# A change to a kernel

A Trainium2 kernel in raw Bass. Each change is traced through the code before it is run; then its result is given, and at the end why.

## The inputs

From the reference program:

~~~python
D_MODEL = 1024
BATCH = 1
SEQ = 128
DEPTH = 2
DEC_BATCH = 1
DEC_SEQ = 512
PAST_LEN = 256
GRID_W = 64
HEAD_DIM = 64
MIX_WIDTH = D_MODEL
GROUP_WIDTH = MIX_WIDTH // 4
GROUP_HEADS = GROUP_WIDTH // HEAD_DIM
GLA_HEADS = GROUP_HEADS
GLA_LOWRANK = 16
GLA_TAU = 16.0
GLA_CHUNK = 64
SWA_HEADS = GROUP_HEADS
SWA_KV_HEADS = 2
SWA_WINDOW = 128
SWA_BLOCK = 128
NA_HEADS = GROUP_HEADS
NA_KH = 8
NA_KW = 16
GDN_HEADS = GROUP_HEADS
GDN_CONV = 3
GDN_CHUNK = 64
D_FF = 2816
N_EXPERTS = 8
TOP_K = 2
D_FF_EXPERT = 1024
N_DENSE = (DEPTH + 1) // 2
N_MOE = DEPTH // 2
ROPE_BASE = 10000.0
CTX_BLOCK = 128
EPS = 1e-6
NEG_INF = -1e30
SWA_KV_WIDTH = SWA_KV_HEADS * HEAD_DIM
IN_SPLITS = [GROUP_WIDTH] * 4 + [GLA_LOWRANK] * 2 + [GROUP_WIDTH, SWA_KV_WIDTH, SWA_KV_WIDTH] + [GROUP_WIDTH] * 3 + [GROUP_WIDTH] * 4 + [GDN_HEADS] * 4
IN_COLS = sum(IN_SPLITS)
kernel_name = 'hybrid_parallel_heads_diffusion_step'
~~~

The reference program's inputs, by name, type and shape:

~~~text
x_prompt: float32 [1, 128, 1024]
x_sample: float32 [1, 512, 1024]
cache_swa_k: float32 [1, 2, 2, 256, 64]
cache_swa_v: float32 [1, 2, 2, 256, 64]
cache_na_k: float32 [1, 2, 4, 256, 64]
cache_na_v: float32 [1, 2, 4, 256, 64]
state_gla: float32 [1, 2, 2, 4, 64, 64]
state_gdn: float32 [1, 2, 2, 4, 64, 64]
c: float32 [1, 1024]
c_ctx: float32 [1024]
w_mod: float32 [2, 1024, 6144]
b_mod: float32 [2, 6144]
norm1_g: float32 [2, 1024]
norm2_g: float32 [2, 1024]
w_in: float32 [2, 1024, 3376]
w_out: float32 [2, 1024, 1024]
gla_wup: float32 [2, 2, 16, 256]
gla_bup: float32 [2, 2, 256]
gla_onorm: float32 [2, 64]
swa_qnorm: float32 [2, 64]
swa_knorm: float32 [2, 64]
swa_sink: float32 [2, 4]
na_qnorm: float32 [2, 64]
na_knorm: float32 [2, 64]
na_rpb: float32 [2, 4, 15, 31]
gdn_conv: float32 [2, 3, 768]
gdn_alog: float32 [2, 2, 4]
gdn_dtbias: float32 [2, 2, 4]
gdn_onorm: float32 [2, 64]
ffn_w1: float32 [1, 1024, 2816]
ffn_w3: float32 [1, 1024, 2816]
ffn_w2: float32 [1, 2816, 1024]
moe_router: float32 [1, 1024, 8]
moe_w1: float32 [1, 8, 1024, 1024]
moe_w3: float32 [1, 8, 1024, 1024]
moe_w2: float32 [1, 8, 1024, 1024]
~~~

## The kernel

This version passes the check below. Parts that the changes do not touch are left out, as marked.

~~~python
from contextlib import ExitStack
import numpy as np
import concourse.bass as bass
from concourse import mybir
F32 = mybir.dt.float32
BF16 = mybir.dt.bfloat16
F16 = mybir.dt.float16
ALU = mybir.AluOpType
ACT = mybir.ActivationFunctionType
AX = mybir.AxisListType
P = 128
D = 1024
KT = D // P
NP_TOK, NS_TOK = 128, 512
T = NP_TOK + NS_TOK
STREAMS = ((0, NP_TOK), (NP_TOK, T))
PIECES = ((0, 512), (512, T))
DEPTH = 2
L = 64
# ... lines 20 to 25 left out
SLOT = KT * WCOL
NSLOT = 4
W_SCALE = 512.0
N_MOD, N_IN, N_OUT = 6 * D // WCOL, 12, D // WCOL
DENSE_ITEMS = FF // WCOL
EXPERT_ITEMS = 4
CAP = 128
# ... lines 33 to 37 left out
AQ, AK, AV, AR, SQ, SK, NQ, NK, DQ, DK, DV, DR, SMALL = 0, 2, 4, 6, 8, 10, 11, 13, 15, 17, 19, 21, 23
NBLK = 24
R_BETA, R_DEC = 32, (64, 96)
C_N1, C_N2, C_BMOD, C_BUP, C_AON, C_SQN, C_SKN, C_SINK, C_NQN, C_NKN, C_CONV, C_ALOG, C_DTB, C_DON, C_EPS, C_ONE, \
    C_ZERO = 0, 8, 16, 64, 68, 69, 70, 71, 75, 76, 77, 95, 96, 97, 98, 99, 100
NPAR = 101
OA, OB, OC, OD = 0, 2, 4, 6
def build(nc, A):
    with ExitStack() as ctx:
        def sb(name, shape, dt=F32):
            return ctx.enter_context(nc.sbuf_tensor(name, shape, dt))
        def sem(name):
            return ctx.enter_context(nc.semaphore(name))
        xT = sb("xT", [P, KT, T])
        hT = sb("hT", [P, KT, T])
        pj = sb("pj", [P, NBLK, T])
        vtok = sb("vtok", [P, 5, V_COLS])
        scan = sb("scan", [P, 8, T])
        ring = sb("ring", [P, NSLOT, SLOT])
        work = sb("work", [P, 20, 256])
        ident = sb("ident", [P, P])
# ... lines 59 to 63 left out
        incl = sb("incl", [P, 2, 2, L], BF16)
        lvl = sb("lvl", [P, 6, 2, 2, L], BF16)
# ... lines 66 to 70 left out
        st_d = [sb(f"st_d{s}", [P, 2, 2, L]) for s in range(2)]
        par = sb("par", [P, DEPTH, NPAR])
# ... lines 73 to 75 left out
        s1 = sb("s1", [P, 2, KT, 2])
        cols = sb("cols", [P, 32])
# ... lines 78 to 80 left out
        before = sb("before", [P, P], BF16)
        tokid = sb("tokid", [P, 5], F16)
        block_expert = sb("block_expert", [P, BLOCKS], mybir.dt.int32)
        ps = ctx.enter_context(nc.psum_tensor("ps", [P, 8 * 512], F32))
        cossin = scan[:, 6:8, 0:NS_TOK]
        cE = hT[:, :, 0:2]
        wk = work[:, :, :].rearrange("p a b -> p (a b)")
# ... lines 88 to 94 left out
        def bank(n, w=512):
            return ps[:, n * 512:n * 512 + w]
        def halves(region, n):
            return region.bitcast(F16)[:, 0:n], region.bitcast(F16)[:, n:2 * n]
        def split_slot(phase, n):
            at = (wk[:, 0:SLOT], wk[:, SLOT:2 * SLOT], scr[:, 0:SLOT], scr[:, SLOT:2 * SLOT])
# ... lines 101 to 122 left out
        names = """front_sq front_sum front_r decay_ready decay_read decay_in decay_ln blocks_ready ht_ready
            m_high m_used m_done s_ready e_ready t_ready hd_high hd_low xt_ready xg_high xg_low
            y_free y_stored oh_ready tab_mm tab_ready xk_mm xk_free diag_ready rt_logits rt_shift rt_exp rt_chosen
            rt_rank slots_ready hrow_copied hrow_stored y_scaled y_summed c_padded row_in row_exp row_scanned
            spread_ready spread_free_v spread_free_a conv_sq conv_sum conv_r ssq_in ssq_out rstd_ready
# ... lines 128 to 138 stand in the diff
        def meet(who, eng):
            met[who] += 1
            eng.drain().then_inc(meeting, 1)
            eng.wait_ge(meeting, 3 * met[who])
# ... lines 143 to 166 left out
        def moe_pool(pool):
            def gather(b):
# ... lines 169 to 173 left out
                pool.indirect_dma_start(out=xin(b), out_offset=None, in_=hrows,
                                        in_offset=bass.IndirectOffsetOnAxis(ap=tab[:, b:b + 1], axis=0)).then_inc(
# ... lines 176 to 215 left out
        def sigmoid(act, l, out, x, scale=1.0):
            zero, one = par[:, l, C_ZERO:C_ZERO + 1], par[:, l, C_ONE:C_ONE + 1]
# ... lines 218 to 297 left out
        def norm_act(act, call, l, early):
# ... lines 299 to 304 left out
            nc.scalar.activation(rstd, rstd, ACT.Exp, bias=par[:, l, C_ZERO:C_ZERO + 1],
                                 scale=-0.5).then_inc(S["rstd_ready"], 1)
            for k in range(1, KT, 2):
                act.wait_ge(S["normed_v"], call * (KT // 2) + k // 2 + 1)
                for s, (a, b) in enumerate(STREAMS):
                    nc.scalar.activation(hT[:, k, a:b], hT[:, k, a:b], ACT.Identity,
                                         bias=mod[:, 24 * w + k, s:s + 1], scale=s1[:, w, k, s:s + 1])
# ... lines 312 to 341 left out
            def split(i):
                if i >= N_IN + 2:
                    return
                if who == "act":
                    if i >= 2:
                        act_wait = l * N_PROD + 2 * (i - 1)
                        eng.wait_ge(S["prod_ready"], act_wait)
                    split_hi(eng, "mix", base_in[l] + i)
                else:
                    split_lo(eng, "mix", base_in[l] + i)
# ... lines 352 to 480 left out
        def chunks(i, s, ahead=0):
            off, n = STEPS[s]
            return (i * L + (off + ahead * L), i * (-L) + (off + (n - 1 - ahead) * L))
        spare = pj[:, 0:8, :].rearrange("p a b -> p (a b)")[:, 4 * 16 * L:4 * 16 * L + 2 * 256].rearrange(
            "p (n c) -> p n c", n=2)
        def buf(i):
            return work[:, i, :] if i < 20 else spare[:, i - 20, :]
        def w4(i):
            return buf(i).rearrange("p (d g c) -> p d g c", d=2, g=2)
        def pd(d, b, j=0):
            o = (4 * d + b) * 512 + P * j
            return ps[:, o:o + P].rearrange("p (g c) -> p g c", g=2)
        def wd(i, d):
            return buf(i)[:, P * d:P * d + P]
        def fd(d, b, j=0, n=1):
            o = (4 * d + b) * 512 + P * j
            return ps[:, o:o + P * n]
        def units(d):
            for g in range(2):
                for p in range(2):
                    yield g, slice(64 * p, 64 * p + 64)
        A_E1, A_E2, A_QD, A_KI, A_KE, A_VS, A_AM, A_KES, A_VTOK, A_QN = range(10)
        def gla_front_act(act, l, s, it, i, ahead):
            zero = par[:, l, C_ZERO:C_ZERO + 1]
# ... lines 505 to 509 left out
        def gla_front_dve(dve, l, s, it, i, ahead):
            for d, t in enumerate(chunks(i, s, ahead)):
                q, k, v = (pj[:, b:b + 2, bass.ds(t, L)] for b in (AQ, AK, AV))
                last = L - 1 if d == 0 else 0
# ... lines 514 to 527 left out
        def gla_dve(dve, l, s, it, i, front):
            ts = chunks(i, s)
# ... lines 530 to 534 left out
                nc.vector.tensor_copy(wd(A_VTOK, d), fd(d, 0, 1)).then_inc(S["gla_evac_v"][d], 1)
            dve.drain()
            front()
            for d, t in enumerate(ts):
                st = st_a[s][:, d]
# ... lines 540 to 544 left out
                nc.vector.tensor_tensor(st, st, pd(d, 2, 1), ALU.add).then_inc(S["gla_done"][d], 1)
        def waited(pe, out):
            nc.tensor.matmul(out, incl[:].rearrange("p d g c -> p (d g c)")[:, 0:P], incl[:, 0, 0, :],
                             start=True, stop=True)
        def corner(d, b):
            o = (4 * d + b) * 512 + 448
            return ps[:, o:o + L]
# ... lines 552 to 573 left out
        def loop_pipelined(eng, l, front, step):
            for s, (_, n) in enumerate(STEPS):
                first = l * 10 + (0 if s == 0 else STEPS[0][1])
                front(s, first, 0, 0)
                with eng.Fori(0, n - 1) as i:
                    step(s, i + first, i, True)
                step(s, first + n - 1, n - 1, False)
# ... lines 581 to 616 left out
        def row(n):
            return pj[:, n, :]
        def conv_dve(dve, l):
# ... lines 620 to 650 left out
            def spread(n):
                dve.wait_ge(S["spread_ready"], 2 * l + n + 1)
                for j in range(0, 4, 2):
                    nc.vector.tensor_copy(scan[:, 4 - 4 * n + j, :], pair(j)).then_inc(S["spread_free_v"], 1)
# ... lines 655 to 657 left out
            nc.vector.scalar_tensor_tensor(z, z, 0.0, row(1), ALU.max, ALU.add)
            dve.drain()
            nc.vector.tensor_scalar(z, z, row(3)[:, 0:1], -1.0, ALU.mult, ALU.mult)
            dve.drain()
            scan_chunks(row(4), z, 0, 64, 96)
            scan_chunks(row(4), z, 1, 96, 128)
            dve.drain().then_inc(S["row_scanned"], 1)
            silu(0)
            spread(0)
# ... lines 667 to 672 stand in the diff
                    x = pj[:, DQ + b, :]
                    nc.vector.scalar_tensor_tensor(x, x, L ** -0.5 if q == 0 else 1.0, tmp(b), ALU.mult, ALU.mult)
# ... lines 675 to 677 left out
        def conv_pe(pe, l):
            for n, (r, rows_, src) in enumerate(((R_BETA, 8, row(2)), (None, 4, row(4)))):
                pe.wait_ge(S["row_exp" if n == 0 else "row_scanned"], l + 1)
                if n:
                    pe.wait_ge(S["spread_free_v"], 4 * l + 2)
                    pe.wait_ge(S["spread_free_a"], 4 * l + 2)
                for j in range(4):
                    r0 = R_DEC[j // 2] if r is None else r
                    for a, b in PIECES:
                        mm = nc.tensor.matmul(pair(j)[:, a:b], sel[r0:r0 + rows_, j, :], src[r0:r0 + rows_, a:b],
                                              start=True, stop=True)
# ... lines 689 to 695 stand in the diff
                        mm = nc.tensor.matmul(pair(b)[:, p0:p1], blk[:, :], tmp(b)[:, p0:p1], start=True, stop=True)
                mm.then_inc(S["conv_sum"], 1)
            meet("pe", pe)
        def conv_act(act, l):
            zero, one = par[:, l, C_ZERO:C_ZERO + 1], par[:, l, C_ONE:C_ONE + 1]
            def spread(n):
                act.wait_ge(S["spread_ready"], 2 * l + n + 1)
                for j in range(1, 4, 2):
                    nc.scalar.copy(scan[:, 4 - 4 * n + j, :], pair(j)).then_inc(S["spread_free_a"], 1)
            act.wait_ge(S["row_in"], l + 1)
            nc.scalar.activation(row(1), row(1), ACT.Exp, bias=zero)
            nc.scalar.activation(row(3)[:, 0:1], par[:, l, C_ALOG:C_ALOG + 1], ACT.Exp, bias=zero, scale=1.0)
            sigmoid(act, l, row(2), pj[:, SMALL, :])
            nc.scalar.activation(row(1), row(1), ACT.Ln, bias=one, scale=1.0)
            act.drain().then_inc(S["row_exp"], 1)
            for q in range(3):
                act.wait_ge(S["conv_ready"], 3 * l + q + 1)
                if q == 2:
                    act.wait_ge(S["conv_sq"], 2 * l + 1)
                sigmoid(act, l, CONV_E[q], wk[:, 2 * q * T:(2 * q + 2) * T]).then_inc(S["conv_exp"], 1)
# ... lines 716 to 721 stand in the diff
                    nc.scalar.activation(tmp(b), pair(b), ACT.Ln, bias=par[:, l, C_EPS:C_EPS + 1], scale=1.0)
                act.drain()
# ... lines 724 to 926 stand in the diff
                    for h in range(4):
                        if kind == "B":
                            p, q, k, o, c, vc = h // 2, SQ + h % 2, SK, OB + h % 2, 0, L * (h // 2)
                            loc = [0] if t == 0 else list(range(max(1, t - 1), min(4, t + 1) + 1))
                        else:
                            p, q, k, o, c, vc = h % 2, NQ + h // 2, NK + h // 2, OC + h // 2, 1 + h // 2, P + L * h
                            loc = [0] if t == 0 else [1, 2, 3, 4]
                        yield dict(t=t, kind=kind, h=h, hs=slice(64 * p, 64 * p + 64), q=q, k=k, o=o, c=c, vc=vc,
# ... lines 935 to 937 left out
        def lbuf(u):
            return wk[:, (u % 3) * 800:(u % 3) * 800 + 800]
# ... lines 940 to 950 left out
                mm = nc.tensor.matmul(bank(b + 1)[:, 0:PAST], q, ck[x["hs"], x["c"], :], start=True, stop=True)
# ... lines 952 to 960 left out
                mm = nc.tensor.matmul(bank(6 + u % 2)[x["hs"], 0:P], v, ptbuf(u)[:, j * P:(j + 1) * P],
                                      start=(j == 0), stop=(j == len(vs) - 1))
# ... lines 963 to 982 left out
        def attn_dve(dve, l):
# ... lines 984 to 990 left out
            def logits(u):
# ... lines 992 to 1002 left out
                else:
                    t = x["t"] - 1
                    bias = rpb[:, x["h"], 7 - 2 * t:15 - 2 * t, :].rearrange("p m c -> p (m c)")
# ... lines 1006 to 1079 left out
        def residual(d, src, g):
            for s, (a, b) in enumerate(STREAMS):
                ins = nc.vector.scalar_tensor_tensor(xT[:, d, a:b], src[:, a:b], mod[:, g + d, s:s + 1],
# ... lines 1083 to 1157 left out
            def copy(g):
                act.wait_ge(S["ht_ready"], g + 1)
                nc.scalar.copy(htok[:, g // 2, 512 * (g % 2):512 * (g % 2) + 512], bank(1 + g % 7)).then_inc(S["hrow_copied"], 1)
# ... lines 1161 to 1521 left out
                nc.vector.tensor_tensor(lo[:, c, :], e, hi[:, c, :], ALU.subtract).then_inc(S["hid_ready"], 1)
# ... lines 1523 to 1527 left out
        def ffn(up, down, split):
# ... lines 1529 to 1532 left out
            for i in range(DENSE_ITEMS):
                q, more = 4 + 12 * i, i + 2 < DENSE_ITEMS
# ... lines 1535 to 1554 left out
        def ffn_act(act, l):
            def split(n, after):
                if after is not None:
                    act.wait_ge(S["f_ready"], after)
                split_hi(act, "ffn", base_ffn[l] + n)
# ... lines 1560 to 1565 left out
        def moe_sp(sp):
# ... lines 1567 to 1572 left out
            for n, x in enumerate(MSEQ):
# ... lines 1574 to 1578 left out
                if n >= NRING:
                    sp.wait_ge(S["m_used"], n - NRING + 1)
                elif n == NSLOT:
                    sp.wait_ge(S["ht_ready"], 10)
                src = A["e13"][bass.ds(e * 8 + (2 * i + x[2]), 1)] if x[0] == "u" else A["e2"][bass.ds(e * 4 + i, 1)]
                sp.dma_start(mring(n), src.rearrange("a p n -> p (a n)")).then_inc(w_loaded[n % NRING], 16)
            for t in range(5):
                sp.wait_ge(S["y_summed"], t + 1)
                sp.dma_start(A["y"][t * P:(t + 1) * P, :], ybuf(t, 0)).then_inc(S["out_stored"], 16)
            sp.wait_ge(S["out_stored"], 16 * 5)
        @block.sync
        def _(sp):
            def load(n, src, width=None, shift=0):
                if isinstance(shift, int) and shift == 0 and n < NSLOT:
                    pass
                else:
                    sp.wait_ge(w_used, shift + (n - NSLOT + 1))
                dst = ring[:, n % NSLOT, :] if width is None else slot3(n)[:, :, 0:width]
                sp.dma_start(dst, src).then_inc(w_loaded[n % NSLOT], 16)
            for dst, name in ((par, "par"), (cT, "cT")):
                sp.dma_start(dst[:], A[name]).then_inc(c_loaded, 16)
            for j in range(NSLOT):
                load(base_mod[0] + j, A["wmod"][0, j])
            consts = [(ident, "ident"), (ones, "ones"), (blk, "blk"), (rot, "rot"), (sel, "sel"),
                      (cmask, "cmask"), (incl, "incl"), (lvl, "lvl"), (swamask, "swamask"), (nmask, "nmask"),
                      (wup, "wup"), (rt, "router"), (tri, "tri"), (before, "before"), (tokid, "tokid"), (xT, "xT")]
            for dst, name in consts:
                sp.dma_start(dst[:], A[name]).then_inc(consts_loaded, 16)
            for l in range(DEPTH):
                for j in range(NSLOT if l == 0 else 0, N_MOD):
                    load(base_mod[l] + j, A["wmod"][l, j])
                for j in range(N_IN):
# ... lines 1611 to 1616 stand in the diff
                if l == 0:
                    load(b, A["d1"][0])
# ... lines 1619 to 1630 left out
        def _(pool):
            for l in range(DEPTH):
                if l > 0:
                    pool.wait_ge(S["attn_done"], l)
                for dst, name in ((ck, "ck"), (cv, "cv"), (st_a[1], "sta"), (st_d[1], "std")):
                    pool.dma_start(dst[:], A[name][l]).then_inc(S["cache_in"], 16)
                pool.wait_ge(S["proj_done"], l + 1)
                pool.dma_start(cossin, A["cossin"]).then_inc(S["cache_in"], 16)
                pool.wait_ge(S["mixer_a_done"], l + 1)
                pool.dma_start(rpb.rearrange("p h m c -> p (h m c)"), A["rpb"][l]).then_inc(S["rpb_loaded"], 16)
                pool.dma_start(A["new_sta"][l], st_a[0][:]).then_inc(S["states_out"], 16)
                pool.wait_ge(S["new_kv"], l + 1)
                pool.dma_start(A["new_k"][l], pj[:, SK, 0:NP_TOK]).then_inc(S["states_out"], 16)
                pool.dma_start(A["new_nk"][l], pj[:, NK:NK + 2, 0:NP_TOK]).then_inc(S["states_out"], 16)
                pool.dma_start(A["new_v"][l], vtok[:, 0, :]).then_inc(S["states_out"], 16)
                pool.wait_ge(S["mixer_d_done"], l + 1)
                pool.dma_start(A["new_std"][l], st_d[0][:]).then_inc(S["states_out"], 16)
            moe_pool(pool)
            pool.wait_ge(S["states_out"], 80 * DEPTH)
        @block.tensor
        def _(pe):
# ... lines 1652 to 1675 left out
        def _(act):
# ... lines 1677 to 1704 left out
        def _(dve):
            dve.wait_ge(c_loaded, 32)
            meet("dve", dve)
            nc.vector.tensor_scalar(cE[:], cE[:], 1.0, None, ALU.add)
# ... lines 1709 to 1711 left out
            nc.vector.tensor_tensor(cT[:], cT[:], cE[:], ALU.mult)
            dve.drain()
# ... lines 1714 to 1720 stand in the diff
                    dve.wait_ge(consts_loaded, 16 * N_CONST)
                norm_dve(dve, 2 * l, early_in(l))
# ... lines 1723 to 1725 left out
                if l > 0:
                    dve.wait_ge(S["states_out"], 80 * l)
                nc.vector.memset(st_a[0][:], 0.0)
                nc.vector.memset(st_d[0][:], 0.0)
                front_dve(dve, l)
                dve.wait_ge(S["cache_in"], 80 * (l + 1))
# ... lines 1732 to 1736 left out
                dve.drain().then_inc(S["mixer_d_done"], 1)
# ... lines 1738 to 1741 left out
                dve.wait_ge(S["states_out"], 80 * (l + 1))
# ... lines 1743 to 1750 left out
def constants():
# ... lines 1752 to 1785 left out
    cs = np.clip(col - 8, 0, L - 16)
# ... lines 1787 to 1793 left out
def layouts(x):
# ... lines 1795 to 1812 left out
    part = [w[:, :, a:b] for a, b in zip(cut[:-1], cut[1:])]
# ... lines 1814 to 1828 left out
    par = np.zeros((P, DEPTH, NPAR), f32)
# ... lines 1830 to 1888 left out
~~~

## The check

Each version is built for the chip and then run in the instruction-level simulator with its race detector on. The run must end, and the outputs must be finite and agree with the reference within bounds. A version can fail by a data race, a semaphore race, a deadlock, NaN or inf, wrong values, a read of memory that it has not written, or a refusal by the build. The simulator fills memory that was never written with NaN and refuses most reads of bytes that still belong to an earlier tile.

## Change 1, to the kernel above

~~~diff
--- before.py
+++ after.py
@@ -128,11 +128,9 @@
             normed_v prod_ready prod_free_v prod_free_a hn_sq hn_sum hn_r w_high h_high h_low proj_done
             conv_ready conv_exp gate_exp rope_ready rope_out sc_ready lg_ready p_ready pn_ready pt_ready
             pt_copied pv_ready pv_free mixer_a_done mixer_d_done rpb_loaded out_ready out_free f_ready
-            f_free f_exp hid_ready out_stored states_out new_kv cache_in attn_done""".split()
+            f_free f_exp hid_ready out_stored states_out new_kv cache_in attn_done gdn_cols gdn_cols_in gdn_cols_ex gdn_mm gdn_el gdn_cp""".split()
         S = {n: sem(n) for n in names}
-        by_direction = """gla_staging gla_exp gla_staged gla_prod gla_evac_v gla_evac_a gla_out gla_done gdn_staged_v gdn_staged_a
-            gdn_dif gdn_prod gdn_at gdn_u gdn_us gdn_x gdn_xs gdn_r0 gdn_tok gdn_rs gdn_u1 gdn_us1 gdn_o
-            gdn_done""".split()
+        by_direction = """gla_staging gla_exp gla_staged gla_prod gla_evac_v gla_evac_a gla_out gla_done""".split()
         S |= {n: [sem(f"{n}{d}") for d in range(2)] for n in by_direction}
         block = ctx.enter_context(nc.Block())
         met = {"pe": 0, "dve": 0, "act": 0}
@@ -667,6 +665,7 @@
             conv(2)
             silu(1)
             spread(1)
+            cols_dve(dve, l)
             for q in range(2):
                 dve.wait_ge(S["conv_r"], 2 * l + q + 1)
                 for b in (2 * q, 2 * q + 1):
@@ -689,7 +688,10 @@
                 mm.then_inc(S["spread_ready"], 1)
             pe.wait_ge(S["spread_free_v"], 4 * l + 4)
             pe.wait_ge(S["spread_free_a"], 4 * l + 4)
+            cols_pe(pe, l)
             for q in range(2):
+                if q:
+                    pe.wait_ge(S["gdn_cols_in"], l + 1)
                 pe.wait_ge(S["conv_sq"], 2 * l + q + 1)
                 for b in (2 * q, 2 * q + 1):
                     for p0, p1 in PIECES:
@@ -716,6 +718,7 @@
                 if q == 1:
                     spread(0)
             spread(1)
+            cols_act(act, l)
             for q in range(2):
                 act.wait_ge(S["conv_sum"], 2 * l + q + 1)
                 for b in (2 * q, 2 * q + 1):
@@ -724,203 +727,299 @@
                 r = wk[:, 2 * q * T:(2 * q + 2) * T]
                 nc.scalar.activation(r, r, ACT.Exp, bias=zero, scale=-0.5).then_inc(S["conv_r"], 1)
             meet("act", act)
-        (D_Q, D_K, D_KE, D_VB, D_KB, D_QD, D_GB, D_BB, D_E, D_DF, D_AT, D_QK, D_KES, D_VBS, D_ATL, D_X, D_XT, D_US,
-         D_R, D_U, D_EG, D_LV1) = range(22)
-        def w3(n, d):
-            return buf(n)[:, P * d:P * d + P].rearrange("p (g c) -> p g c", g=2)
-        def bc(c):
-            return c.unsqueeze(2).to_broadcast([P, 2, L])
-        D_LV = (D_ATL, D_LV1)
+        WAVES = ((0, 0, 0), (1, 2, 8), (1, 4, 6), (1, 6, 4), (1, 8, 2))
+        NW = len(WAVES)
+        EARLY = ("P", "U0", "U1", "X1", "U2", "X2", "U3", "X3")
+        LATE = ("U4", "X4", "U5", "X5", "W", "NQ", "C0", "C1")
+        DVE_EARLY = (("lv0", "lv1"), ("x0",), ("qk",), ("x1",), ("kb",), ("x2",), ("ke",), ("x3",))
+        DVE_LATE = (("lv5",), ("x4",), ("qd",), ("x5",), (), ("qn",), ("s0",), ("s1",))
+        ACT_EARLY = (("ex",), (), ("us1",), (), ("us2",), (), ("us3",), ())
+        ACT_LATE = (("us4",), (), ("us5",), (), ("wk",), ("nm",), (), ())
+        def interleave(early, late):
+            n, at = 0, {}
+            for w in range(NW + 1):
+                for i in range(8):
+                    for wave, names in ((w - 1, late[i]), (w, early[i])):
+                        if 0 <= wave < NW:
+                            for name in names:
+                                n += 1
+                                at[wave, name] = n
+            return at
+        PE_AT = interleave([(x,) for x in EARLY], [(x,) for x in LATE])
+        DVE_AT, ACT_AT = interleave(DVE_EARLY, DVE_LATE), interleave(ACT_EARLY, ACT_LATE)
+        def gdn_wait(eng, kind, l, w, name):
+            at = {"gdn_mm": PE_AT, "gdn_el": DVE_AT, "gdn_cp": ACT_AT}[kind]
+            eng.wait_ge(S[kind], l * len(at) + at[w, name])
+        pjf = pj[:, 0:8, :].rearrange("p a b -> p (a b)")
+        csb = pj[:, 7, 0:80]
+        c_gc, c_end, c_last, c_beta, c_egc, c_kec, c_gl, c_egb = (pj[:, 7, 80 + 40 * j:120 + 40 * j] for j in range(8))
+        eye = pj[:, 7, 400:400 + L]
+        wave_b = [work[:, :, :].rearrange("p a b -> p (a b)"), hT[:, OB:OB + 4, :].rearrange("p a b -> p (a b)")]
+        wave_a = ring[:, :, :].rearrange("p a b -> p (a b)")
+        (G_E, G_QD, G_AT, G_LV0, G_LV1, G_X, G_XT, G_US, G_W, _, G_KB, _, G_QK, G_KE, G_N) = range(15)
+        def gbuf(w, n, size=512):
+            if w % 2 == 0:
+                return wave_a[:, 512 * n:512 * n + size]
+            return wave_b[0][:, 512 * n:512 * n + size] if n < 10 else wave_b[1][:, 512 * (n - 10):512 * (n - 10) + size]
+        def gunit(w, n, u):
+            return gbuf(w, n)[:, L * u:L * u + L]
+        def gbank(w, n):
+            return bank(4 * (w % 2) + n)
+        def gdir(x, d):
+            return x[:, 256 * d:256 * d + 256].rearrange("p (g c) -> p g c", g=2)
+        def gdir4(x, d):
+            return x[:, 256 * d:256 * d + 256].rearrange("p (g n c) -> p g n c", g=2, n=2)
+        def gtok(w, d):
+            a = WAVES[w][1 + d]
+            return slice(a * L, a * L + 2 * L)
+        def gchunk(w, d, m):
+            a = WAVES[w][1 + d] + m
+            return slice(a * L, a * L + L)
+        def gcols(c, w, d):
+            a = WAVES[w][1 + d]
+            return c.rearrange("p (a e) -> p e a", e=4)[:, 2 * d:2 * d + 2, a:a + 2].unsqueeze(3).to_broadcast([P, 2, 2, L])
+        def gcol(c, w, d, g, m):
+            j = 4 * (WAVES[w][1 + d] + m) + 2 * d + g
+            return c[:, j:j + 1]
+        def gunits():
+            for d in range(2):
+                for g in range(2):
+                    for m in range(2):
+                        for p in range(2):
+                            yield d, g, m, 4 * d + 2 * g + m, slice(64 * p, 64 * p + 64)
         def alternate(x, v, which):
             return x.rearrange("p (n two s) -> p n two s", two=2, s=2 ** v)[:, :, which, :]
-        def gdn_front_dve(dve, l, s, it, i, ahead, part):
-            ts = chunks(i, s, ahead)
+        def blocks_of(x, v):
+            return x.rearrange("p (n s) -> p n s", s=2 ** v)
+        def cols_pe(pe, l):
+            for a in range(10):
+                at = slice(a * L, a * L + L)
+                for p in range(2):
+                    out = ps[64 * p:64 * p + 64, 7 * 512 + 128 + 8 * a:7 * 512 + 136 + 8 * a]
+                    for d in range(2):
+                        r = R_DEC[d]
+                        nc.tensor.matmul(out[:, 2 * d:2 * d + 2], row(4)[r:r + 4, at], ident[r:r + 4, r + p:r + p + 3:2],
+                                         start=True, stop=True)
+                    mm = nc.tensor.matmul(out[:, 4:8], row(2)[R_BETA:R_BETA + 8, at],
+                                          ident[R_BETA:R_BETA + 8, R_BETA + p:R_BETA + p + 7:2], start=True, stop=True)
+            mm.then_inc(S["gdn_cols"], 1)
+        def cols_dve(dve, l):
             tt = nc.vector.tensor_tensor
-            if part == 0:
-                for d, t in enumerate(ts):
-                    at = bass.ds(t, L)
-                    nc.vector.tensor_copy(w3(D_GB, d), scan[:, 2 * d:2 * d + 2, at])
-                    nc.vector.tensor_copy(w3(D_K, d), pj[:, DK:DK + 2, at])
-                    nc.vector.tensor_copy(w3(D_BB, d), scan[:, 4 + 2 * d:6 + 2 * d, at])
-                    tt(w3(D_VB, d), pj[:, DV:DV + 2, at], scan[:, 4 + 2 * d:6 + 2 * d, at], ALU.mult)
-            elif part == 1:
-                for d, t in enumerate(ts):
-                    for h in range(2):
-                        hs = slice(64 * h, 64 * h + 64)
-                        tt(w3(D_DF, d)[hs], w3(D_GB, d)[hs], ident[hs, hs].unsqueeze(1).to_broadcast([64, 2, L]),
-                           ALU.mult)
-                    last = L - 1 if d == 0 else 0
-                    nc.vector.tensor_copy(cols[:, 4 + 2 * d:6 + 2 * d].unsqueeze(2), w3(D_GB, d)[:, :, last:last + 1])
-                    nc.vector.tensor_copy(w3(D_Q, d), pj[:, DQ:DQ + 2, bass.ds(t, L)])
+            dve.wait_ge(S["gdn_cols"], l + 1)
+            nc.vector.tensor_copy(csb, ps[:, 7 * 512 + 128:7 * 512 + 208])
+            tt(eye, incl[:, 0, 0], incl[:, 1, 0], ALU.mult)
+            dve.wait_ge(S["spread_free_a"], 4 * l + 4)
+            last = c_last.rearrange("p (a e) -> p e a", e=4)
+            nc.vector.tensor_copy(last[:, 0:2], scan[:, 0:2, L - 1::L])
+            nc.vector.tensor_copy(last[:, 2:4], scan[:, 2:4, 0::L])
+            dve.drain()
+            cs = csb.rearrange("p (a e) -> p a e", e=8)
+            nc.vector.tensor_copy(c_gc.rearrange("p (a e) -> p a e", e=4), cs[:, :, 0:4])
+            nc.vector.tensor_copy(c_beta.rearrange("p (a e) -> p a e", e=4), cs[:, :, 4:8])
+            tt(c_end.rearrange("p (a e) -> p a e", e=4), c_last.rearrange("p (a e) -> p a e", e=4), cs[:, :, 0:4], ALU.subtract)
+            dve.drain().then_inc(S["gdn_cols_in"], 1)
+        def cols_act(act, l):
+            act.wait_ge(S["gdn_cols_in"], l + 1)
+            nc.scalar.activation(pj[:, 7, 240:360], pj[:, 7, 80:200], ACT.Exp,
+                                 bias=par[:, l, C_ZERO:C_ZERO + 1]).then_inc(S["gdn_cols_ex"], 1)
+        def cols_end_dve(dve, l):
+            dve.wait_ge(S["gdn_cols_ex"], l + 1)
+            nc.vector.tensor_tensor(c_egb, c_egc, c_beta, ALU.mult)
+        def gdn_pe(pe, l, w, x):
+            K, Q, V = ((lambda h, g, at, r=r: pj[h, r + g, at]) for r in (DK, DQ, DV))
+            if x == "P":
+                if w >= 2:
+                    gdn_wait(pe, "gdn_el", l, w - 2, "s1")
+                waited(pe, gbank(w, 0)[:, 448:512])
+                for d, g, m, u, h in gunits():
+                    at, c = gchunk(w, d, m), slice(L * u, L * u + L)
+                    nc.tensor.matmul(gbank(w, 0)[h, c], K(h, g, at), K(h, g, at), start=True, stop=True)
+                    nc.tensor.matmul(gbank(w, 1)[h, c], K(h, g, at), Q(h, g, at), start=True, stop=True)
+                    nc.tensor.matmul(gbank(w, 2)[h, c], K(h, g, at), ident[h, h], start=True, stop=True)
+                    mm = nc.tensor.matmul(gbank(w, 3)[h, c], V(h, g, at), ident[h, h], start=True, stop=True)
+            elif x[0] == "U":
+                v = int(x[1])
+                gdn_wait(pe, "gdn_el", l, w, "lv0" if v == 0 else f"x{v - 1}")
+                waited(pe, gbank(w, 0)[:, 448:512])
+                for d, g, m, u, h in gunits():
+                    mm = nc.tensor.matmul(gbank(w, 0)[h, L * u:L * u + L], gunit(w, (G_LV0, G_LV1)[v % 2], u)[h],
+                                          ident[h, h] if v == 0 else gunit(w, G_X, u)[h], start=True, stop=True)
+            elif x[0] == "X":
+                v = int(x[1])
+                gdn_wait(pe, "gdn_cp", l, w, f"us{v}")
+                if v == 1:
+                    gdn_wait(pe, "gdn_el", l, w, "qk")
+                waited(pe, gbank(w, 1)[:, 448:512])
+                for d, g, m, u, h in gunits():
+                    us, xt = gunit(w, G_US, u)[h], gunit(w, G_XT, u)[h]
+                    c = slice(32 * u, 32 * u + 32)
+                    if v < 5:
+                        nc.tensor.matmul(blocks_of(gbank(w, 1)[h, c], v), xt, alternate(us, v, d), start=True, stop=True)
+                    c = slice(256 + 32 * u, 256 + 32 * u + 32)
+                    mm = nc.tensor.matmul(blocks_of(gbank(w, 1)[h, c], v), us, alternate(xt, v, 1 - d),
+                                          start=True, stop=True)
+            elif x == "W":
+                gdn_wait(pe, "gdn_el", l, w, "x5")
+                waited(pe, gbank(w, 2)[:, 448:512])
+                for d, g, m, u, h in gunits():
+                    c = 2 * L * (u % 4)
+                    mm = nc.tensor.matmul(gbank(w, 2 + d)[h, c:c + 2 * L], gunit(w, G_XT, u)[h],
+                                          gbuf(w, G_KB, 1024)[h, 2 * L * u:2 * L * u + 2 * L], start=True, stop=True)
+            elif x == "NQ":
+                gdn_wait(pe, "gdn_cp", l, w, "wk")
+                waited(pe, gbank(w, 0)[:, 448:512])
+                for d, g, m, u, h in gunits():
+                    wk_ = gbuf(w, G_W, 1024)[h, 2 * L * u + L:2 * L * u + 2 * L]
+                    nc.tensor.matmul(gbank(w, 0)[h, L * u:L * u + L], wk_, gunit(w, G_KE, u)[h], start=True, stop=True)
+                    mm = nc.tensor.matmul(gbank(w, 1)[h, L * u:L * u + L], wk_, gunit(w, G_QK, u)[h], start=True, stop=True)
+            else:
+                n = int(x[1])
+                if n == 0:
+                    gdn_wait(pe, "gdn_cp", l, w, "nm")
+                    gdn_wait(pe, "gdn_el", l, w, "qn")
+                    if w:
+                        gdn_wait(pe, "gdn_el", l, w - 1, "s1")
+                else:
+                    gdn_wait(pe, "gdn_el", l, w, "s0")
+                waited(pe, gbank(w, 2)[:, 448:512])
+                s = WAVES[w][0]
+                for d, g, m, u, h in gunits():
+                    if m != (n if d == 0 else 1 - n):
+                        continue
+                    c = slice(L * (2 * d + g), L * (2 * d + g) + L)
+                    st, wv_ = st_d[s][h, d, g], gbuf(w, G_W, 1024)[h, 2 * L * u:2 * L * u + L]
+                    nc.tensor.matmul(gbank(w, 2)[h, c], gunit(w, G_N, u)[h], st, start=True, stop=False)
+                    nc.tensor.matmul(gbank(w, 2)[h, c], gunit(w, G_KE, u)[h], wv_, start=False, stop=True)
+                    nc.tensor.matmul(gbank(w, 3)[h, c], st, gunit(w, G_QD, u)[h], start=True, stop=False)
+                    mm = nc.tensor.matmul(gbank(w, 3)[h, c], wv_, gunit(w, G_QK, u)[h], start=False, stop=True)
+            mm.then_inc(S["gdn_mm"], 1)
+        def gdn_act(act, l, w, i, late):
+            zero = par[:, l, C_ZERO:C_ZERO + 1]
+            x = (LATE if late else EARLY)[i]
+            if x == "P":
+                if w >= 2:
+                    gdn_wait(act, "gdn_mm", l, w - 2, "C1")
+                for d in range(2):
+                    for g in range(2):
+                        for m in range(2):
+                            nc.scalar.activation(gunit(w, G_E, 4 * d + 2 * g + m), scan[:, 2 * d + g, gchunk(w, d, m)],
+                                                 ACT.Relu, bias=gcol(c_gc, w, d, g, m), scale=-1.0)
+                for d in range(2):
+                    nc.scalar.activation(gdir(gbuf(w, G_QD), d), scan[:, 2 * d:2 * d + 2, gtok(w, d)], ACT.Exp, bias=zero)
+                act.drain()
+                nc.scalar.activation(gbuf(w, G_E), gbuf(w, G_E), ACT.Exp, bias=zero, scale=-1.0).then_inc(S["gdn_cp"], 1)
+            elif x[0] == "U" and x != "U0":
+                gdn_wait(act, "gdn_mm", l, w, x)
+                nc.scalar.copy(gbuf(w, G_US), gbank(w, 0)).then_inc(S["gdn_cp"], 1)
+            elif x == "W":
+                gdn_wait(act, "gdn_mm", l, w, "W")
+                nc.scalar.copy(gbuf(w, G_W, 1024), ps[:, (4 * (w % 2) + 2) * 512:(4 * (w % 2) + 4) * 512]).then_inc(S["gdn_cp"], 1)
+            elif x == "NQ":
+                gdn_wait(act, "gdn_mm", l, w, "NQ")
+                nc.scalar.mul(gbuf(w, G_N), gbank(w, 0), -1.0).then_inc(S["gdn_cp"], 1)
+        def level(w, v):
+            tt = nc.vector.tensor_tensor
+            return tt(gbuf(w, (G_LV0, G_LV1)[v % 2]).rearrange("p (d u c) -> p d u c", d=2, u=4),
+                      gbuf(w, G_AT).rearrange("p (d u c) -> p d u c", d=2, u=4),
+                      lvl[:, v, :, 0, :].unsqueeze(2).to_broadcast([P, 2, 4, L]), ALU.mult)
+        def gdn_dve(dve, l, w, i, late):
+            tt = nc.vector.tensor_tensor
+            x = (LATE if late else EARLY)[i]
+            ident8 = eye.unsqueeze(1).to_broadcast([P, 8, L])
+            def g8(n):
+                return gbuf(w, n).rearrange("p (u c) -> p u c", u=8)
+            if x == "P":
+                gdn_wait(dve, "gdn_cp", l, w, "ex")
+                for d in range(2):
+                    tt(gdir(gbuf(w, G_AT), d), scan[:, 4 + 2 * d:6 + 2 * d, gtok(w, d)], gdir(gbuf(w, G_E), d), ALU.mult)
                 dve.drain()
+                gdn_wait(dve, "gdn_mm", l, w, "P")
+                tt(gbuf(w, G_AT), gbank(w, 0), gbuf(w, G_AT), ALU.mult)
+                dve.drain()
+                level(w, 0).then_inc(S["gdn_el"], 1)
+                level(w, 1)
+                dve.drain()
+                tt(g8(G_XT), ident8, g8(G_LV0), ALU.subtract).then_inc(S["gdn_el"], 1)
+            elif x == "U0":
+                gdn_wait(dve, "gdn_mm", l, w, "U0")
+                tt(g8(G_X), ident8, gbank(w, 0).rearrange("p (u c) -> p u c", u=8), ALU.subtract).then_inc(S["gdn_el"], 1)
+            elif x[0] == "U":
+                v = int(x[1])
+                if v < 5:
+                    ins = level(w, v + 1)
+                if v == 1:
+                    tt(gbuf(w, G_QK).rearrange("p (d u c) -> p d u c", d=2, u=4),
+                       gbank(w, 1).rearrange("p (d u c) -> p d u c", d=2, u=4),
+                       incl[:, :, 0, :].unsqueeze(2).to_broadcast([P, 2, 4, L]), ALU.mult)
+                    dve.drain()
+                    tt(gbuf(w, G_QK), gbuf(w, G_QK), gbuf(w, G_E), ALU.mult).then_inc(S["gdn_el"], 1)
+                elif v == 2:
+                    kb = gbuf(w, G_KB, 1024).rearrange("p (d g n k c) -> p d k g n c", d=2, g=2, n=2, k=2)
+                    for d in range(2):
+                        tt(kb[:, d, 0], gdir4(gbank(w, 3), d), gcols(c_beta, w, d), ALU.mult)
+                        ins = tt(kb[:, d, 1], gdir4(gbank(w, 2), d), gcols(c_egb, w, d), ALU.mult)
+                    ins.then_inc(S["gdn_el"], 1)
+                elif v == 3:
+                    for d in range(2):
+                        ins = tt(gdir4(gbuf(w, G_KE), d), gdir4(gbank(w, 2), d), gcols(c_kec, w, d), ALU.mult)
+                    ins.then_inc(S["gdn_el"], 1)
+                elif v == 4:
+                    ins.then_inc(S["gdn_el"], 1)
+                else:
+                    for d in range(2):
+                        ins = tt(gdir(gbuf(w, G_QD), d), gdir(gbuf(w, G_QD), d), pj[:, DQ:DQ + 2, gtok(w, d)], ALU.mult)
+                    ins.then_inc(S["gdn_el"], 1)
+            elif x[0] == "X":
+                v = int(x[1])
+                gdn_wait(dve, "gdn_mm", l, w, x)
                 for d in range(2):
-                    nc.vector.tensor_reduce(cols[:, 2 * d:2 * d + 2], w3(D_DF, d), AX.X, ALU.add)
-                    tt(w3(D_E, d), bc(cols[:, 4 + 2 * d:6 + 2 * d]), w3(D_GB, d), ALU.subtract)
-            elif part == 2:
+                    half = slice(256 * d, 256 * d + 256)
+                    if v < 5:
+                        y = alternate(gbuf(w, G_X)[:, half], v, d)
+                        tt(y, y, blocks_of(gbank(w, 1)[:, 128 * d:128 * d + 128], v), ALU.subtract)
+                    y = alternate(gbuf(w, G_XT)[:, half], v, 1 - d)
+                    ins = tt(y, y, blocks_of(gbank(w, 1)[:, 256 + 128 * d:384 + 128 * d], v), ALU.subtract)
+                ins.then_inc(S["gdn_el"], 1)
+            elif x == "NQ":
+                gdn_wait(dve, "gdn_mm", l, w, "NQ")
+                tt(gbuf(w, G_QD), gbuf(w, G_QD), gbank(w, 1), ALU.subtract).then_inc(S["gdn_el"], 1)
+            elif x[0] == "C":
+                n = int(x[1])
+                gdn_wait(dve, "gdn_mm", l, w, x)
+                dve.drain()
+                s = WAVES[w][0]
                 for d in range(2):
-                    tt(w3(D_DF, d), w3(D_GB, d), bc(cols[:, 2 * d:2 * d + 2]), ALU.subtract)
-                dve.drain()
-                for d in range(2):
-                    tt(w3(D_DF, d), w3(D_DF, d), incl[:, d], ALU.mult).then_inc(S["gdn_dif"][d], 1)
-            elif part == 3:
-                for d in range(2):
-                    dve.wait_ge(S["gdn_staged_a"][d], it + 1)
-                    tt(wd(D_KE, d), wd(D_K, d), wd(D_E, d), ALU.mult).then_inc(S["gdn_staged_v"][d], 1)
-            else:
-                for d in range(2):
-                    tt(wd(D_KB, d), wd(D_K, d), wd(D_EG, d), ALU.mult)
-                    tt(w3(D_DF, d), w3(D_DF, d), incl[:, d], ALU.mult)
-                    for h in range(2):
-                        hs = slice(64 * h, 64 * h + 64)
-                        nc.vector.tensor_copy(w3(D_X, d)[hs], ident[hs, hs].unsqueeze(1).to_broadcast([64, 2, L]))
-                dve.drain()
-                for d in range(2):
-                    tt(wd(D_KB, d), wd(D_KB, d), wd(D_BB, d), ALU.mult)
-                    tt(wd(D_BB, d), wd(D_BB, d), wd(D_DF, d), ALU.mult)
-        def gdn_dve(dve, l, s, it, i, front):
-            ts = chunks(i, s)
-            tt = nc.vector.tensor_tensor
-            for d in range(2):
-                dve.wait_ge(S["gdn_prod"][d], it + 1)
-                tt(wd(D_AT, d), fd(d, 0), wd(D_BB, d), ALU.mult)
-                tt(wd(D_QK, d), fd(d, 0, 1), wd(D_DF, d), ALU.mult)
-                dve.drain()
-                tt(w3(D_LV[0], d), w3(D_AT, d), lvl[:, 0, d], ALU.mult).then_inc(S["gdn_at"][d], 1)
-            for d in range(2):
-                tt(wd(D_QD, d), wd(D_EG, d), wd(D_Q, d), ALU.mult)
-                nc.vector.tensor_copy(cols[:, 8 + 2 * d:10 + 2 * d], cols[:, 12 + 2 * d:14 + 2 * d])
-            dve.drain()
-            for d in range(2):
-                tt(wd(D_XT, d), wd(D_X, d), wd(D_LV[0], d), ALU.subtract)
-            for v in range(6):
-                for d in range(2):
-                    if v < 5:
-                        tt(w3(D_LV[(v + 1) % 2], d), w3(D_AT, d), lvl[:, v + 1, d], ALU.mult)
-                    if v == 0:
-                        dve.wait_ge(S["gdn_u"][d], it * 6 + 1)
-                        tt(wd(D_X, d), wd(D_X, d), fd(d, 2), ALU.subtract).then_inc(S["gdn_xs"][d], 1)
-                        continue
-                    dve.wait_ge(S["gdn_x"][d], it * 5 + v)
-                    if v < 5:
-                        x = alternate(wd(D_X, d), v, d)
-                        tt(x, x, alternate(fd(d, 3), v, d), ALU.subtract)
-                    x = alternate(wd(D_XT, d), v, 1 - d)
-                    tt(x, x, alternate(fd(d, 3, 1), v, 1 - d), ALU.subtract).then_inc(S["gdn_xs"][d], 1)
-                if v < 4:
-                    front(v)
-                dve.drain()
-            for d in range(2):
-                dve.wait_ge(S["gdn_tok"][d], it + 1)
-                dve.wait_ge(S["gdn_r0"][d], it + 1)
-                tt(wd(D_R, d), wd(D_VBS, d), fd(d, 0, 2), ALU.subtract).then_inc(S["gdn_rs"][d], 1)
-            front(4)
-            for d, t in enumerate(ts):
-                st = st_d[s][:, d]
-                o = hT[:, OD:OD + 2, bass.ds(t, L)]
-                dve.wait_ge(S["gdn_o"][d], it + 1)
-                tt(st, st, bc(cols[:, 8 + 2 * d:10 + 2 * d]), ALU.mult)
-                tt(o, o, pd(d, 2), ALU.add)
-                dve.drain()
-                tt(st, st, pd(d, 2, 1), ALU.add).then_inc(S["gdn_done"][d], 1)
-        def gdn_front_act(act, l, it):
-            zero = par[:, l, C_ZERO:C_ZERO + 1]
-            for d in range(2):
-                act.wait_ge(S["gdn_dif"][d], it + 1)
-                nc.scalar.activation(wd(D_E, d), wd(D_E, d), ACT.Exp, bias=zero)
-                nc.scalar.activation(wd(D_DF, d), wd(D_DF, d), ACT.Exp, bias=zero)
-                nc.scalar.activation(cols[:, 12 + 2 * d:14 + 2 * d], cols[:, 4 + 2 * d:6 + 2 * d], ACT.Exp, bias=zero)
-                nc.scalar.activation(wd(D_EG, d), wd(D_GB, d), ACT.Exp, bias=zero).then_inc(S["gdn_staged_a"][d], 1)
-        def gdn_act(act, l, s, it, i, front):
-            for d in range(2):
-                act.wait_ge(S["gdn_prod"][d], it + 1)
-                nc.scalar.copy(wd(D_KES, d), fd(d, 1))
-                nc.scalar.copy(wd(D_VBS, d), fd(d, 1, 1)).then_inc(S["gdn_tok"][d], 1)
-            for v in range(1, 6):
-                for d in range(2):
-                    act.wait_ge(S["gdn_u"][d], it * 6 + (v + 1))
-                    nc.scalar.copy(wd(D_US, d), fd(d, 2)).then_inc(S["gdn_us"][d], 1)
-                if v == 3:
-                    front()
-            for d in range(2):
-                act.wait_ge(S["gdn_u1"][d], it + 1)
-                nc.scalar.copy(wd(D_U, d), fd(d, 1, 2)).then_inc(S["gdn_us1"][d], 1)
-        def gdn_front_pe(pe, it):
-            for d in range(2):
-                pe.wait_ge(S["gdn_staged_v"][d], it + 1)
-                waited(pe, corner(d, 0))
-                for g, h in units(d):
-                    nc.tensor.matmul(pd(d, 0)[h, g], w4(D_K)[h, d, g], w4(D_K)[h, d, g], start=True, stop=True)
-                    nc.tensor.matmul(pd(d, 0, 1)[h, g], w4(D_K)[h, d, g], w4(D_Q)[h, d, g], start=True, stop=True)
-                    nc.tensor.matmul(pd(d, 1)[h, g], w4(D_KE)[h, d, g], ident[h, h], start=True, stop=True)
-                    mm = nc.tensor.matmul(pd(d, 1, 1)[h, g], w4(D_VB)[h, d, g], ident[h, h], start=True, stop=True)
-                mm.then_inc(S["gdn_prod"][d], 1)
-        def gdn_pe(pe, s, it, front):
-            for v in range(6):
-                for d in range(2):
-                    if v == 0:
-                        pe.wait_ge(S["gdn_at"][d], it + 1)
-                    else:
-                        pe.wait_ge(S["gdn_xs"][d], it * 6 + v)
-                    waited(pe, corner(d, 2))
-                    for g, h in units(d):
-                        mm = nc.tensor.matmul(pd(d, 2)[h, g], w4(D_LV[v % 2])[h, d, g],
-                                              ident[h, h] if v == 0 else w4(D_X)[h, d, g], start=True, stop=True)
-                    mm.then_inc(S["gdn_u"][d], 1)
-                for d in range(2):
-                    if v == 0:
-                        continue
-                    pe.wait_ge(S["gdn_us"][d], it * 5 + v)
-                    waited(pe, corner(d, 3))
-                    for g, h in units(d):
-                        if v < 5:
-                            nc.tensor.matmul(alternate(pd(d, 3)[h, g], v, d), w4(D_XT)[h, d, g],
-                                             alternate(w4(D_US)[h, d, g], v, d), start=True, stop=True)
-                        mm = nc.tensor.matmul(alternate(pd(d, 3, 1)[h, g], v, 1 - d), w4(D_US)[h, d, g],
-                                              alternate(w4(D_XT)[h, d, g], v, 1 - d), start=True, stop=True)
-                    mm.then_inc(S["gdn_x"][d], 1)
-                if v == 0:
-                    for d in range(2):
-                        pe.wait_ge(S["gdn_at"][d], it + 1)
-                        pe.wait_ge(S["gdn_done"][d], it + 1)
-                        waited(pe, corner(d, 0))
-                        for g, h in units(d):
-                            mm = nc.tensor.matmul(pd(d, 0, 2)[h, g], w4(D_KB)[h, d, g], st_d[s][h, d, g],
-                                                  start=True, stop=True)
-                        mm.then_inc(S["gdn_r0"][d], 1)
-            for d in range(2):
-                pe.wait_ge(S["gdn_tok"][d], it + 1)
-                pe.wait_ge(S["gdn_xs"][d], it * 6 + 6)
-                pe.wait_ge(S["gdn_rs"][d], it + 1)
-                waited(pe, corner(d, 1))
-                for g, h in units(d):
-                    mm = nc.tensor.matmul(pd(d, 1, 2)[h, g], w4(D_XT)[h, d, g], w4(D_R)[h, d, g],
-                                          start=True, stop=True)
-                mm.then_inc(S["gdn_u1"][d], 1)
-            for d in range(2):
-                pe.wait_ge(S["gdn_us1"][d], it + 1)
-                waited(pe, corner(d, 2))
-                for g, h in units(d):
-                    nc.tensor.matmul(pd(d, 2)[h, g], st_d[s][h, d, g], w4(D_QD)[h, d, g], start=True, stop=False)
-                    nc.tensor.matmul(pd(d, 2)[h, g], w4(D_U)[h, d, g], w4(D_QK)[h, d, g], start=False, stop=True)
-                    mm = nc.tensor.matmul(pd(d, 2, 1)[h, g], w4(D_KES)[h, d, g], w4(D_U)[h, d, g],
-                                          start=True, stop=True)
-                mm.then_inc(S["gdn_o"][d], 1)
-            front()
+                    m = n if d == 0 else 1 - n
+                    for g in range(2):
+                        st, c = st_d[s][:, d, g], L * (2 * d + g)
+                        nc.vector.scalar_tensor_tensor(st, st, gcol(c_gl, w, d, g, m), gbank(w, 2)[:, c:c + L],
+                                                       ALU.mult, ALU.add)
+                    o = hT[:, OD:OD + 2, gchunk(w, d, m)]
+                    ins = tt(o, o, gbank(w, 3)[:, 2 * L * d:2 * L * d + 2 * L].rearrange("p (g c) -> p g c", g=2), ALU.add)
+                ins.then_inc(S["gdn_el"], 1)
+        def gdn_all_pe(pe, l):
+            for w in range(NW + 1):
+                for i in range(8):
+                    if w > 0:
+                        gdn_pe(pe, l, w - 1, LATE[i])
+                    if w < NW:
+                        gdn_pe(pe, l, w, EARLY[i])
+        def gdn_all_act(act, l):
+            for w in range(NW + 1):
+                for i in range(8):
+                    if w > 0:
+                        gdn_act(act, l, w - 1, i, True)
+                    if w < NW:
+                        gdn_act(act, l, w, i, False)
         def gdn_all_dve(dve, l):
-            def front(s, it, i, ahead):
-                for part in range(5):
-                    gdn_front_dve(dve, l, s, it, i, ahead, part)
-                    dve.drain()
-            loop_pipelined(dve, l, front, lambda s, it, i, more: gdn_dve(
-                dve, l, s, it, i, lambda part: gdn_front_dve(dve, l, s, it + 1, i, 1, part) if more else None))
-        def gdn_all_act(act, l):
-            loop_pipelined(act, l, lambda s, it, i, ahead: gdn_front_act(act, l, it),
-                           lambda s, it, i, more: gdn_act(
-                               act, l, s, it, i, lambda: gdn_front_act(act, l, it + 1) if more else None))
-        def gdn_all_pe(pe, l):
-            loop_pipelined(pe, l, lambda s, it, i, ahead: gdn_front_pe(pe, it),
-                           lambda s, it, i, more: gdn_pe(
-                               pe, s, it, lambda: gdn_front_pe(pe, it + 1) if more else None))
+            cols_end_dve(dve, l)
+            dve.drain()
+            for w in range(NW + 1):
+                for i in range(8):
+                    if w > 0:
+                        gdn_dve(dve, l, w - 1, i, True)
+                    if w < NW:
+                        gdn_dve(dve, l, w, i, False)
         def attn_units():
             for t in range(5):
                 for kind in "BC":
@@ -1611,6 +1710,7 @@
                     load(base_in[l] + j, A["win"][l, j])
                 for j in range(2):
                     load(base_in[l] + N_IN + j, A["wv"][l, j])
+                sp.wait_ge(S["mixer_d_done"], l + 1)
                 for j in range(N_OUT):
                     load(base_out[l] + j, A["wout"][l, j])
                 b = base_ffn[l]
@@ -1714,7 +1814,6 @@
             for d in range(2):
                 dve.drain().then_inc(S["gla_done"][d], 1)
                 dve.drain().then_inc(S["gla_staging"][d], 1)
-                dve.drain().then_inc(S["gdn_done"][d], 1)
             for l in range(DEPTH):
                 mod_dve(dve, l)
                 if l == 0:
~~~

### Trace

1. Hunks in order.
 - Names: adds gdn_cols, gdn_cols_in, gdn_cols_ex, gdn_mm, gdn_el, gdn_cp; removes the per-direction gdn semaphores.
 - conv_dve, conv_pe, conv_act: call cols_dve, cols_pe, cols_act. PE at q=1 waits for gdn_cols_in. Touches bank 7 columns 128:208, pj block 7, scan, rows 2 and 4.
 - GDN body: five unrolled waves replace the loop. Buffers are ring (even waves), work and hT[2:6] (odd). Banks are 4*(w%2)+0..3.
 - SP: waits for mixer_d_done before the wout loads.
 - DVE start: the gdn_done seed is removed.

2. Sizes. NBLK 24 over N_IN 12 items gives WCOL 256, so SLOT is 2048 and ring 8192 floats. The highest buffer, G_N=14, ends at 15*512=7680. work has 5120 = 10*512, and G_W (8, size 1024) ends exactly there. hT[2:6] has 4*640=2560 = 5*512, for buffers 10..14. Block 7: csb 0:80, eight columns 80:400, eye 400:464, under 640. All fit.

3. Counters. PE increments once per step: 16*5=80 per layer. DVE at "P" increments on `level(w, 0)` and on XT (lv0, lv1), then x0, qk, x1, kb, x2, ke, x3; late lv5, x4, qd, x5, qn, s0, s1. That matches DVE_EARLY and DVE_LATE, 16 per wave. ACT: ex, us1..us5, wk, nm = 8 per wave. The issue loops visit late of w-1 and then early of w, as `interleave` does. Wave 0 P has PE count 1; wave 1 P comes after wave 0's U4, count 10. Each counter has one incrementing engine, and the per-layer offset is len(at). No ambiguous wait.

4. cols_pe: does bank 7 still hold something live? pair(3) covers banks 6 and 7, columns 0:128 of 7. PE first waits for spread_free_v and spread_free_a at 4l+4, so its readers are finished. DVE reads 128:208 after gdn_cols; PE reaches pair(3) again only at q=1, after gdn_cols_in. Closed. Meanwhile q=0 writes banks 0..3.

5. cols_pe operands: lhsT row(4)[r:r+4, 64 tokens], rhs ident[r:r+4, r+p:r+p+3:2], two columns selecting heads p and p+2. For r=96, p=1 they are 97 and 99. Beta takes 8 rows and four columns. Column order 2d+g matches scan[2d+g] and gcol's 4a+2d+g. Starts 32, 64, 96 match legal row tiles, output starts 0 and 64 legal column tiles.

6. Do these matmuls collide with each other? Row tiles 64, 96 and 32 write the same bank 7 quadrants back to back. The Trainium skill's PSUM page warns that TensorE writes from different row tiles into one bank × quadrant can collide, with wrong sums at 1-2 columns. Nothing between them waits. On silicon this is an open hazard. The bytes are disjoint and on one queue; whether the check models a row-tile overlap is not shown. Left as a risk.

7. cols_dve same-engine reads: `last` reads scan[0] and scan[2], which DVE's spread(1) has just written. The path is spread_free_v → PE → gdn_cols → DVE, so those writes are complete. The odd rows come from ACT, and `dve.wait_ge(S["spread_free_a"], 4 * l + 4)` closes them. A drain stands before c_end reads c_last and csb. L-1::L and 0::L give 10 elements, as do the destinations. ACT's Exp over 80:200 into 240:360 fills egc, kec, gl after gdn_cols_in. c_egb waits for gdn_cols_ex, then drains. Closed.
   Cycle? DVE waits for PE and ACT spread(1); ACT waits for gdn_cols_in after its spread; right before `cols_pe` PE waits only for spreads. No cycle in the printed lines.

8. Wave 0, early. ACT writes E = relu(gc-gb), drains, exp(-E), ex. DVE AT = beta*E, drain, times bank 0, drain, lv0. PE U0 waits for lv0 and overwrites bank 0, whose AT read was drained. LV1 and XT are finished before x0, which U1 waits for. At U1 DVE writes LV0 for v=2; its reader U0 was waited for. At U2 it writes LV1; U1 precedes X1, waited. At U4 it writes LV1 after X3. Closed.

9. Bank 1: the QK product is read at DVE U1; PE X1 has `gdn_wait(pe, "gdn_el", l, w, "qk")`. Later X v overwrites it after U v waited for x{v-1}. Bank 0: U v follows X v-1, which waited for us{v-1}. X shapes at v=1: output 16 two-column blocks per unit; DVE takes 256/4=64 blocks from both sides. At v=5, X is skipped and the XT side has 4 blocks of 32 on both sides. ACT reads bank 0 while DVE reads 1, or 2 and 3: no shared bank.

10. Late. W waits for x5, past kb and ke, and overwrites banks 2 and 3; `waited`'s corner 448:512 is rewritten by u=3. NQ waits for wk. ACT negates bank 0 while DVE reads bank 1; C0 waits for both nm and qn. DVE's qd write before qn's read: qd → later el x5 → PE W → ACT wk → NQ → DVE, complete. Closed.

11. Algebra: X[V·beta, K·egc·beta] gives Wv and Wk. N=-(WkᵀKE), so Nᵀst+KEᵀWv plus gl*st is the old state step. Output is stᵀ(QD-WkᵀQK)+WvᵀQK. The relu clamp alters only entries that incl or lvl masks. It agrees.

12. State across waves: C0 of w waits for s1 of w-1; C1 waits for s0. Wave 0 direction 0 takes chunks 0,1 and direction 1 takes 1,0; waves 1 to 4 take 2..9 and 9..2. The output add repeats a chunk, but each C step drains first. scalar_tensor_tensor has one PSUM tensor and an SBUF pointer. C accumulation groups close before the next opens in their bank.

13. Reuse: wave 2 ACT P waits for C1 mm of wave 0, ending PE reads; PE P waits for s1 of wave 0, ending bank 2/3 reads, with nm already passed. Wave 4 likewise. Waves w and w-1 use opposite bank halves. Closed.

14. Ring: would a wout load land in wave data? `sp.wait_ge(S["mixer_d_done"], l + 1)` stands before the loads, and that increment is a DVE drain; wave 4's s1 follows all PE and ACT use. No mixer D step needs SP. The three `meet` calls separate conv scratch and projection reads from wave 0 and 1 writes.

15. Deciding definitions of rpb, CONV_E and the OD initialisation are left out. rpb is loaded after mixer_a_done, and its place, like CONV_E's relation to pj block 7, cannot be settled.

16. No failure follows from the printed lines. The riskiest new access is ring as scratch, closed by the SP wait of step 14. What remains is the row-tile overlap of step 6 and the unseen views. The forecast is a pass.

Verdict before the run: it passes the check (chance of passing: 75 in 100).

### Result

The version failed with a data race.

~~~text
PsumBankConflict: PSUM bank conflict (core 0): PE WRITE(ps) and the earlier PE WRITE(ps) both use PSUM bank 7, partitions 0-31, and nothing orders them: the earlier instruction is PE instruction #2168 and engine PE is only synchronized with PE instructions through #2167. PSUM collision: two Tensor Engine matmuls from different row tiles (stationary operands at SBUF partitions 64 and 96, tiling mode 32x64) write the same PSUM bank quadrant (partitions 0-63 and 0-63) without ordering. The PE array runs different row tiles of one tiling mode concurrently; on trn2 this is NRT error 1004 (PSUM_COLLISION) at 4 or more fp32 columns per matmul and silently wrong sums at 1-2 columns.
Prior Instruction I-4319 :  PE Matmult wait:S[spread_free_a]>=4 out=[dt.float32@ps_set+3712:[[4096, 64], [1, 2]]] in=[dt.float32@ident_set+8256:[[128, 4], [2, 2]], dt.float32@pj_set+985600:[[15360, 4], [1, 64]]] start_tensor_calc=True stop_tensor_calc=True tile_size=(32, 64) tile_position=(64, 0) 
Current Instruction I-4320 :  PE Matmult out=[dt.float32@ps_set+3714:[[4096, 64], [1, 2]]] in=[dt.float32@ident_set+12384:[[128, 4], [2, 2]], dt.float32@pj_set+1477120:[[15360, 4], [1, 64]]] start_tensor_calc=True stop_tensor_calc=True tile_size=(32, 64) tile_position=(96, 0) 
~~~

## Trying a fix

Step 6 found this: I-4319 (tile_position (64, 0)) and I-4320 ((96, 0)) write bank 7 from `cols_pe` with no wait; the `R_BETA` tile repeats it. The repair tried here orders the three row tiles. Grouping by tile needs two PE waits per layer; the printed wave matmuls pair row and column halves.

~~~diff
--- before.py
+++ after.py
@@ -793,18 +793,16 @@
             return x.rearrange("p (n s) -> p n s", s=2 ** v)
         def cols_pe(pe, l):
-            for a in range(10):
-                at = slice(a * L, a * L + L)
-                for p in range(2):
-                    out = ps[64 * p:64 * p + 64, 7 * 512 + 128 + 8 * a:7 * 512 + 136 + 8 * a]
-                    for d in range(2):
-                        r = R_DEC[d]
-                        nc.tensor.matmul(out[:, 2 * d:2 * d + 2], row(4)[r:r + 4, at], ident[r:r + 4, r + p:r + p + 3:2],
-                                         start=True, stop=True)
-                    mm = nc.tensor.matmul(out[:, 4:8], row(2)[R_BETA:R_BETA + 8, at],
-                                          ident[R_BETA:R_BETA + 8, R_BETA + p:R_BETA + p + 7:2], start=True, stop=True)
-            mm.then_inc(S["gdn_cols"], 1)
+            for n, (src, r, k, c) in enumerate(((row(4), R_DEC[0], 4, 0), (row(4), R_DEC[1], 4, 2), (row(2), R_BETA, 8, 4))):
+                if n:
+                    pe.wait_ge(S["gdn_cols"], 3 * l + n)
+                for a in range(10):
+                    o = 7 * 512 + 128 + 8 * a + c
+                    for p in range(2):
+                        mm = nc.tensor.matmul(ps[64 * p:64 * p + 64, o:o + k // 2], src[r:r + k, a * L:a * L + L],
+                                              ident[r:r + k, r + p:r + p + k - 1:2], start=True, stop=True)
+                mm.then_inc(S["gdn_cols"], 1)
         def cols_dve(dve, l):
             tt = nc.vector.tensor_tensor
-            dve.wait_ge(S["gdn_cols"], l + 1)
+            dve.wait_ge(S["gdn_cols"], 3 * (l + 1))
             nc.vector.tensor_copy(csb, ps[:, 7 * 512 + 128:7 * 512 + 208])
             tt(eye, incl[:, 0, 0], incl[:, 1, 0], ALU.mult)
~~~

Each row tile now starts after the last matmul of the previous one has completed, and within a tile the two values of `p` write different quadrants. `gdn_cols` rises by three per layer, PE waits at 3l+1 and 3l+2, and DVE waits at 3l+3, so the counts agree. The same columns receive the same values. The larger risk is a second fault behind this one, in views whose definitions are left out. Chance of passing: 77 in 100.

The patched version failed with a data race.

~~~text
RaceCondition: Single-core race (core 0)
WRITE(ring) without proper synchronization with prior op READ(ring) which is DVE instruction #398, but this WRITE is only synchronized with DVE instructions through #397.
Prior Instruction I-23341 : DVE TensorTensor out=[dt.float32@ring_set+3072:[[8192, 128], [1, 512]]] in=[dt.float32@pj_set+4880:[[15360, 128], [0, 8], [1, 64]], dt.float32@ring_set+1536:[[8192, 128], [1, 512]]] op=AluOpType.subtract  update:S[gdn_el]++1
Current Instruction I-23344 : DVE TensorTensor out=[dt.float32@ring_set+1536:[[8192, 128], [1, 512]]] in=[dt.float32@ring_set+1024:[[8192, 128], [1, 512]], dt.bfloat16@lvl_set+512:[[1536, 128], [128, 2], [0, 4], [1, 64]]] op=AluOpType.mult 
~~~

### A second try, on top of the first

The first fault is gone: the run no longer names `cols_pe`, and another fault that it hid now shows. In `gdn_dve`, I-23341 is the XT write of step "P"; it reads G_LV0, ring offset 1536 = 512 * 3. The next DVE step, U0, waits only for the PE step that started after `lv0`, and `lv0` precedes XT. At U1, `level(w, v + 1)` with v = 1 overwrites G_LV0 (I-23344), ordered only through #397. Change 1 brought in these lines, and step 8 checked only the PE reader U0. A repair must order XT's read before that write. A drain ahead of `level` supplies it for every wave. The other level writes, at U2 to U4, have their earlier accesses covered by PE waits on x1 to x3.

~~~diff
--- before.py
+++ after.py
@@ -945,4 +945,5 @@
                 v = int(x[1])
                 if v < 5:
+                    dve.drain()
                     ins = level(w, v + 1)
                 if v == 1:
~~~

The drain completes XT's read of G_LV0 before U1 overwrites that buffer, in even and odd waves alike. It touches no semaphore, so every count stands, and a drain on DVE alone adds no cycle. The in-place updates of X, XT, QD and the state have a drain or a PE round trip between them. The remaining risk is the later waves and the left-out users of ring, work and hT. Chance of passing: 77 in 100.

The patched version passed the check.

The run confirms both hunks together; the drain was not tested without the first, and the patched version was not run on a chip. Only U1's drain is needed: at U2, U3 and U4 it adds order that other waits already give. Their "PE waits on x1 to x3" is off by one: DVE has waited for X1, X2 and X3, behind PE U steps that waited for x0, x1 and x2.

## Why change 1 failed

Two rules decide the case. The Trainium skill's PSUM page and the first message give the first: different row tiles of one tiling mode may not write one bank × quadrant unordered. Disjoint columns do not help. Before the change no such matmuls existed: DVE took the decay column by `nc.vector.tensor_reduce`.

The second message gives the other: on DVE, the check does not take queue order alone to order a write after an earlier read of the same bytes. A drain must stand between them, or a wait that covers the read. The removed code had one: it read the level-0 buffer for XT before the loop over `v` and rewrote that buffer in the pass `v` = 1, after the `dve.drain()` that closed the pass `v` = 0.

A chip would be harmed by the first fault. The skill measured silently wrong sums at 1-2 columns, the decay width, and error 1004 at four or more, the beta width. For the second, what the skill measured between two DVE operations is a read after a write, so harm from this write after a read is not shown.

The trace in hindsight. Step 6 found the place and rightly called it an open hazard on silicon, but left open whether the check would report it. It noted that "The bytes are disjoint and on one queue". Neither protects, since the rule goes by bank × quadrant and concerns two TensorE writes. Step 16 was wrong to say that no failure follows from the printed lines and to rank the ring as the riskiest access: both faults stand in printed lines.

Step 8 fell short. For the v=2 write of LV0 it names PE U0 as the reader and says "Closed", but `tt(g8(G_XT), ident8, g8(G_LV0), ALU.subtract)` on DVE reads it too. PE U1 waits for x0, a later count than that read's lv1, but the DVE branch for U1 has no wait for PE U1 ahead of `level`. The ordering exists on PE and never comes back to DVE in time. The patched version puts a drain there.

To carry over. When a change adds small-K matmuls that pack their outputs into one PSUM bank, list each one's stationary start partition and output quadrants: two row tiles of one tiling mode in the same bank × quadrant need ordering, even with disjoint columns on one queue. When a buffer is reused, list every reader, those on the writing engine included, and find the drain or wait that covers each.
